# A change to a kernel

A Trainium2 kernel in raw Bass. Each change is traced through the code before it is run; then its result is given, and at the end why.

## The inputs

From the reference program:

~~~python
D_MODEL = 1024
BATCH = 1
SEQ = 512
DEPTH = 2
GRID_W = 64
CTX_LEN = 256
HEAD_DIM = 64
ROPE_THETA = 10000.0
Q_BLOCK = 128
MLA_HEADS = 8
MLA_Q_RANK = 256
MLA_KV_RANK = 128
MLA_NOPE = 64
MLA_ROPE = 32
MLA_V = 64
SWA_HEADS = 8
SWA_KV_HEADS = 2
SWA_GROUP = SWA_HEADS // SWA_KV_HEADS
WINDOW = 128
DIFF_HEADS = D_MODEL // (2 * HEAD_DIM)
D_FF = 2816
ALPHA = (2 * DEPTH) ** 0.25
BETA = (8 * DEPTH) ** -0.25
LN_EPS = 1e-5
RMS_EPS = 1e-6
NEG_INF = -1e30
N_EVEN = (DEPTH + 1) // 2
N_ODD = DEPTH // 2
EVEN_Q_SIZES = (MLA_Q_RANK, SWA_HEADS * HEAD_DIM)
EVEN_KV_SIZES = (MLA_KV_RANK, MLA_ROPE, SWA_KV_HEADS * HEAD_DIM, SWA_KV_HEADS * HEAD_DIM)
EVEN_Q_COLS = sum(EVEN_Q_SIZES)
EVEN_IN = EVEN_Q_COLS + sum(EVEN_KV_SIZES)
EVEN_OUT = MLA_HEADS * MLA_V + SWA_HEADS * HEAD_DIM
DIFF_QK_COLS = DIFF_HEADS * 2 * HEAD_DIM
ODD_IN = 3 * DIFF_QK_COLS
ODD_OUT = DIFF_HEADS * 2 * HEAD_DIM
DEPTH_2 = 1
SSM_WIDTH = D_MODEL // 2
SSM_GROUP = 16
SSM_STATE = 64
DT_MIN = 1e-3
def setup_inputs(seed=0):
    out = dict(first_inputs(seed))
    for name, value in second_inputs(seed + 1).items():
        if name != "x":
            out[name + "_2"] = value
    return out
def setup_inputs(seed=0):
    import zlib
    import numpy as np
    out = dict(_drawn_inputs(seed))
    spreads = {}
    factors = {'b_mod': 7.227,
     'ln1_g': 2.992,
     'ln1_b': 2.835,
     'ln2_g': 3.077,
     'ffn_conv_b': 8.0,
     'mla_q_norm': 8.0,
     'mla_w_qb': 5.814,
     'mla_kv_norm': 8.0,
     'swa_sink': 31.842,
     'diff_lam_q1': 8.0,
     'diff_lam_k1': 5.751,
     'diff_lam_q2': 38.0,
     'diff_lam_k2': 64.0,
     'diff_subln_g': 64.0,
     'mix_norm_g_2': 2.919,
     'ssm_lam_re_2': 200.0,
     'q_norm_g_2': 29.467,
     'k_norm_g_2': 30.691,
     'cmp_pe_2': 12.269,
     'ffn_norm_g_2': 13.573,
     'ln2_b': 4.091,
     'ssm_lam_im_2': 42.776,
     'ssm_b_re_2': 57.928,
     'ssm_b_im_2': 57.464,
     'ssm_c_re_2': 57.408,
     'ssm_c_im_2': 57.296,
     'ssm_log_dt_2': 44.368}
    for name, (base, spread) in spreads.items():
        noise = np.random.default_rng([zlib.crc32(name.encode()), seed]).standard_normal(out[name].shape)
        drawn = base * np.exp(spread * noise) if base else spread * noise
        out[name] = jnp.asarray(drawn.astype(out[name].dtype))
    for name, factor in factors.items():
        out[name] = (out[name] * factor).astype(out[name].dtype)
    return out
~~~

## The kernel

This version passes the check below. Parts that the changes do not touch are left out, as marked.

~~~python
import math
from contextlib import ExitStack
import numpy as np
import concourse.bass as bass
from concourse import mybir
F32 = mybir.dt.float32
F32R = mybir.dt.float32r
I32 = mybir.dt.int32
ALU = mybir.AluOpType
ACT = mybir.ActivationFunctionType
AX_X = mybir.AxisListType.X
P = 128
D = 1024
KD = D // P
S, L = 512, 256
T = S + L
# ... lines 17 to 19 left out
HD = 64
MLA_H, NOPE, ROPE = 8, 64, 32
MLA_D = NOPE + ROPE
SWA_H, KV_H = 8, 2
DIFF_H = 8
# ... lines 25 to 28 left out
SSM_G, SSM_P, SSM_W = 32, 64, 16
SSM_T = SSM_G * SSM_P // P
CMP_BLOCK = 32
# ... lines 32 to 37 stand in the diff
HALF = 12
PLAIN = ("mod", "w_qb", "w_kvb", "cmp1", "cmp2")
PS_RING = 4
ALL = ((0, S, 0), (S, L, 1))
# ... lines 42 to 58 left out
def mod1_chunks(half, m, down=False):
    if down:
        step = HALF - 1 + m if half == 0 else None
    else:
        step = m - 1 if half == 0 else m - 1 + KD
# ... lines 64 to 73 left out
HEAD_OF = [p + 4 * t for p in range(4) for t in range(2)]
STEP = 4
CHUNKS = S // STEP
TURNED_AT = {14: (3, 2), 15: (1,), 17: (0,)}
EARLY = 2 * KD
def mod_steps():
    steps, given = [], {0: EARLY, 1: 0}
    def step(where, layer, n):
# ... lines 82 to 89 stand in the diff
        for down, tiles_ in ((False, ms), (True, range(KD if half == 0 else 0))):
            for m in tiles_:
                if mod1_chunks(half, m, down):
                    step(("ffn", half, down, m), 1, len(mod1_chunks(half, m, down)))
    step(("ffn", 1, True, 0), 1, 0)
# ... lines 95 to 102 stand in the diff
    for key in IN2:
        w += [("in2",) + key] + [chunk for at, chunk in CMP_AT if at == key]
    for m in range(KD):
        w += [("mg", m, b) for b in range(3)] + [("glu", m), ("ycy", m)]
    w += [("mix2", m) for m in range(KD)] + ff_chunks(2)
    return w
def chunk_floats(key):
    if key[0] == "down" and key[4] == 1:
# ... lines 111 to 116 stand in the diff
          ("lam", 4 * HD), ("subln", 1), ("mix_g", 8), ("ffn_g", 8), ("lam_re", 16), ("lam_im", 16),
          ("log_dt", 16), ("ssm_d", 4), ("conv2", 12), ("qn", 1), ("kn", 3), ("pe", 32), ("sel", 2)]
CONSTS = [("ident", 128), ("rot64", 128), ("rot32", 32), ("cos64", S), ("sin64", S),
          ("before", 128), ("after", 128), ("ones", 1), ("cmp_mask", 64),
          ("head_rows", 8), ("m1024", 128), ("m64", 128)]
def columns(table):
    at, out = 0, {}
# ... lines 124 to 129 left out
def build(nc, io, known):
# ... lines 131 to 133 left out
    s_index = {k: n for n, k in enumerate(splits)}
    msteps = mod_steps()
    m_index = {where: n for n, (where, _, _) in enumerate(msteps)}
    with ExitStack() as ctx:
        def sb(name, shape, dt=F32):
            return ctx.enter_context(nc.sbuf_tensor(name, shape, dt))
        X = sb("X", [P, KD, T])
# ... lines 141 to 144 left out
        Y = sb("Y", [P, Y_N])
        HS = nc.alloc_sbuf_tensor_at("HS", [P, H_N], F32R, offset=h_at)
# ... lines 147 to 160 left out
        PS = [PSA[:, i, :] for i in range(PS_RING)] + [PSF[:, 3584:4096], PSF[:, 3072:3584],
                                                       PSF[:, 512:1024], PSF[:, 1536:2048],
                                                       PSF[:, 2560:3072]]
        PAIR_T = PSF[:, 2048:3584]
        def const(name, rows=slice(0, P)):
            a, n = C_AT[name]
            return C[rows, a:a + n]
        def par(name, lo=0, n=None, rows=slice(0, P)):
            a, m = P_AT[name]
            return PR[rows, a + lo:a + lo + (m - lo if n is None else n)]
# ... lines 171 to 182 left out
        weights_split = sem("weights_split")
# ... lines 184 to 189 left out
        rope32_landed = sem("rope32_landed")
# ... lines 191 to 211 left out
        low_rank_normed = sem("low_rank_normed")
        low_rank_squared = sem("low_rank_squared")
# ... lines 214 to 225 left out
        rope_done = sem("rope_done")
# ... lines 227 to 237 left out
        psum_filled = [sem(f"psum_filled{i}") for i in range(len(PS))]
        psum_drained = [sem(f"psum_drained{i}") for i in range(len(PS))]
# ... lines 240 to 242 left out
        def one(name, key=None):
            given[name] = given.get(name, 0) + 1
            known[name, key] = given[name]
            return 1
        def value(name, key=None):
            return known.get((name, key), 1)
        def take(key, at=None):
            if at is None:
                given["jobs"] = given.get("jobs", -1) + 1
                at = given["jobs"] % PS_RING
            given["slot", at] = given.get(("slot", at), 0) + 1
            known["job", key] = (at, given["slot", at])
        def slot(key):
            return known.get(("job", key), (0, 1))[0]
        def turn(key):
            return known.get(("job", key), (0, 1))[1]
# ... lines 259 to 262 left out
        def w_last_job(key, *chunk):
            known["chunk", w_index[chunk]] = ("job", key)
# ... lines 265 to 284 left out
        def part(buf, at, *dims):
            n = int(np.prod(dims))
            v = buf[:, at:at + n]
            if len(dims) == 1:
                return v
            names = "abcd"[:len(dims)]
            return v.rearrange(f"p ({' '.join(names)}) -> p {' '.join(names)}",
                               **dict(zip(names, dims)))
        HT2 = part(HS, 0, 2, KD, T)
# ... lines 294 to 301 stand in the diff
        PTSWA = part(Y, 16 * T, 2, 2 * T)
        QA = part(Y, 20 * T, 2, T)
        KVA = part(Y, 22 * T, T)
        KR = part(Y, 23 * T, T)
# ... lines 306 to 316 left out
        MEANS = {T: part(Y, 16896, P), S: HTMP[:, 0, S:S + P]}
        ROOTS = {T: part(Y, 17024, P), S: HTMP[:, 0, S + P:T]}
        ROOTS2, MIX_SUM = HTMP[:, 1, S:S + P], HTMP[:, 1, S + P:T]
        SQUARES = {"ln1_0": (part(Y, 10240, KD, S), part(Y, 8192, KD, L)),
# ... lines 321 to 325 left out
        for m, at, rest in ((4, 0, 7680), (5, 2048, 8192), (6, 4096, 8704), (7, 10240, 17664)):
# ... lines 327 to 333 left out
        for chunk, buf, at in ((("up", 0, 1), YS, 12288), (("gate", 0, 2), YS, 14336),
                               (("diff_in", 3), YS, 10240), (("diff_in", 4), YS, 12288),
                               (("up", 1, 1), HS, 8192), (("gate", 1, 2), HS, 10240),
                               (("in2", "u", 3), YS, 0), (("in2", "cb", 0), YS, 2048),
                               (("up", 2, 1), YS, 16384), (("gate", 2, 2), YS, 12288)):
# ... lines 339 to 384 left out
        BP = {3: BB, 2: part(H32, 8192, 2, SSM_T, 32), 1: part(H32, 9216, 2, SSM_T, 32)}
# ... lines 386 to 389 left out
        NP = [part(Y, at, 1024) for at in (8192, 9216, 10240, 14848)]
# ... lines 391 to 449 left out
        HOME_FREE = {"ln1_0": lambda k: 0, "ln2_0": lambda k: 6 if k > 2 else 4, "ln1_1": lambda k: 4,
                     "ln2_1": lambda k: 5 if k > 3 else 4, "ffn_norm": lambda k: 5 if k > 3 else 4}
        REST_FREE = {"ln2_0": lambda k: KD - 1, "ln2_1": lambda k: 7 if k > 3 else 6,
                     "ffn_norm": lambda k: 7 if k > 3 else 6}
        block = ctx.enter_context(nc.Block())
        SWA_UNITS = [("swa", p, i) for p in range(SWA_H // 2) for i in range(6)]
        MLA_UNITS = [("mla", p, i) for p in range(MLA_H // 2) for i in range(6)]
# ... lines 457 to 463 stand in the diff
        def key_tiles(u):
            kind, h, i = u
# ... lines 466 to 501 left out
        def _(sp):
# ... lines 503 to 514 left out
            for c in range(3, len(wplan)):
                if c == W_RING:
                    sp.dma_start(C[:], io["consts"]).then_inc(consts_landed, 16)
                if c >= W_RING:
                    before = wplan[c - W_RING]
                    if before in s_index:
                        sp.wait_ge(weights_split, s_index[before] + 1)
# ... lines 522 to 529 left out
        def _(pe):
# ... lines 531 to 541 left out
            def parts(chunk, cols=P):
                home = split_home(s_index[chunk])
                k = chunk_floats(chunk) // cols
                return home[:, :, 0:k * cols].rearrange("p a (k c) -> p a k c", c=cols)
            def products(out, w, x, first, last):
                mm(out, w[0], x[0], first, False)
                mm(out, w[0], x[1], False, False)
                return mm(out, w[1], x[0], False, last)
            def tile(key, chunk, src, rngs, K=KD, k0=0, release=True, at=None, between=None):
                pe.wait_ge(weights_split, s_index[chunk] + 1)
                w = parts(chunk)
                take(key, at)
                if turn(key) > 1:
                    pe.wait_ge(psum_drained[slot(key)], turn(key) - 1)
                ps = PS[slot(key)]
                for k in range(K):
                    for lo, n, _ in rngs:
                        ins = products(ps[:, lo:lo + n], (w[:, 0, k0 + k], w[:, 1, k0 + k]),
                                       (src[:, 0, k, lo:lo + n], src[:, 1, k, lo:lo + n]),
                                       k == 0, k == K - 1)
                    if k == K - 1:
                        ins.then_inc(psum_filled[slot(key)], 1)
                    if between:
# ... lines 565 to 584 stand in the diff
                    ins = mm(out[g:g + 32, :], silu_c[:, k, :], w[:, k, :], k < 4, k >= 4)
                return ins
            def early_products(q):
                key = ("early", q, "products")
# ... lines 589 to 594 left out
            def early_sums(q):
# ... lines 596 to 599 left out
                pe.wait_ge(psum_drained[slot(("early", q, "products"))], turn(("early", q, "products")))
# ... lines 601 to 603 left out
            def mod_matmuls(n, ps):
                sums, products = mod_columns(n)
# ... lines 606 to 625 left out
            def first_tiles(jobs, name, src, rngs, between=None):
                ws = []
                for key, chunk in jobs:
                    pe.wait_ge(weights_split, s_index[chunk] + 1)
# ... lines 630 to 645 left out
            def mean(key, name, tiles, rngs, ready=None):
                def rhs(k, lo, n):
                    return tiles(k)[:, lo:lo + n]
                take(key)
                if turn(key) > 1:
                    pe.wait_ge(psum_drained[slot(key)], turn(key) - 1)
                ps = PS[slot(key)]
                K = ready[1]
                for k in range(K):
                    ready[0](k)
                    for lo, n, _ in rngs:
                        ins = mm(ps[:, lo:lo + n], const(name), rhs(k, lo, n), k == 0, k == K - 1)
                ins.then_inc(psum_filled[slot(key)], 1)
            def first_tiles_of(jobs, name, src, rngs, between, last=1):
# ... lines 660 to 663 left out
                for r, (lo, n, _) in enumerate(rngs):
                    for k in range(KD):
                        pe.wait_ge(input_ready, value("input_ready", (name, r, k)))
                        for (key, chunk), w in zip(jobs, ws):
                            if r == k == 0:
                                pe.wait_ge(weights_split, s_index[chunk] + 1)
# ... lines 670 to 687 left out
            def column_sums(key, what, r, ks):
                lo, n, _ = norm_ranges(key)[r]
                q = n // 4
                for k in ks:
                    if k == 0:
                        fixed((key, what, r), 5)
                    if what == "mean":
                        tile_ = made_by(key, r, k)
                        pe.wait_ge(psum_drained[slot(tile_)], turn(tile_))
                        src = X[:, k, lo:lo + n]
                    else:
                        pe.wait_ge(squared, value("squared", (key, r, k)))
                        src = SQUARES[key][r][:, k, :]
# ... lines 701 to 712 left out
            def spread(key, what, r):
# ... lines 714 to 716 left out
                if what == "mean":
                    pe.wait_ge(psum_drained[5], turn((key, "mean", r)))
# ... lines 719 to 764 left out
            def rotate(key, src, name="rot64", rows=slice(0, P)):
                take((key, "rot"))
                if turn((key, "rot")) > 1:
                    pe.wait_ge(psum_drained[slot((key, "rot"))], turn((key, "rot")) - 1)
                ps = PS[slot((key, "rot"))]
                mm(ps[rows, 0:S], const(name, rows), src, True, True).then_inc(psum_filled[slot((key, "rot"))], 1)
            def pair_attention(units, score, values):
# ... lines 772 to 785 left out
                def transposes(u, n):
# ... lines 787 to 791 left out
                    for t in range(2):
                        pe.wait_ge(psum_drained[slot((u, "scores", t))], turn((u, "scores", t)))
                        rows = pair_rows(u, n, t)
# ... lines 795 to 798 left out
                def output(u, n):
# ... lines 800 to 806 left out
                    tiles = key_tiles(u)
# ... lines 808 to 833 left out
            def down_tile(key, chunks, ms, rngs, n, wait=False, release=True, at=None, between=None):
# ... lines 835 to 837 left out
                for c, chunk in enumerate(chunks):
                    pe.wait_ge(weights_split, s_index[chunk] + 1)
# ... lines 840 to 899 left out
            def early_modulation(k):
                if k % 2 == 0 and k < 6:
                    early_sums(k // 2 + 1)
                elif k % 2 and k < 5:
                    early_products(k // 2 + 2)
            first_tiles([(key, ("even_in", n)) for n, key in enumerate(EVEN_JOBS[:3])], "even", HT2, ALL,
                        early_modulation)
# ... lines 907 to 942 stand in the diff
            wq = [W[:, w_slot("w_qb", k), 0:768] for k in range(2)]
            for h in range(MLA_H):
                project(("qm", h), lambda k: wq[k][:, h * MLA_D:(h + 1) * MLA_D], 2,
# ... lines 946 to 951 stand in the diff
            for h in range(MLA_H):
                project(("km", h), lambda k: w[:, h * HD:(h + 1) * HD], 1,
                        lambda k, lo, n: KVA[:, lo:lo + n], ALL, slice(0, HD))
                pe.wait_ge(psum_drained[slot(("qm", h))], turn(("qm", h)))
                rotate(("qm", h), QM[64:96, h, 0:S], "rot32", slice(64, 96))
# ... lines 957 to 964 left out
            pe.wait_ge(rope_done, value("rope_done", ("qm", MLA_H - 1)))
# ... lines 966 to 972 left out
            def mix0_tile(m, r, between):
                tile(("mix0", r, m), ("mix0", m), HT2, ALL[r:r + 1], release=r == 1 and m < 3, at=m % 3,
                     between=between)
# ... lines 976 to 1012 left out
            for g in range(2):
                for c in range(4):
                    chunk = ("diff_in", 16 + 4 * g + c)
                    pe.wait_ge(weights_split, s_index[chunk] + 1)
                    w = parts(chunk, S)
                    for t in range(6):
# ... lines 1019 to 1029 left out
                        if g and c == 3 and t in (3, 4):
                            if t == 3:
                                for what in ("dq", "dk"):
                                    pe.wait_ge(rope_done, value("rope_done", (what, 7)))
# ... lines 1034 to 1414 left out
        def _(act):
            def link(ins):
                n = steps["act_step"] = steps["act_step"] + 1
                ins.then_inc(act_step, 1)
                act.wait_ge(act_step, n)
            def copy_out(key, dst, rows=slice(0, P), lo=0, n=T, scale=1.0, func=ACT.Copy):
                act.wait_ge(psum_filled[slot(key)], turn(key))
                ps = PS[slot(key)]
                act.activation(dst, ps[rows, lo:lo + n], func, scale=scale).then_inc(psum_drained[slot(key)], 1)
            def root(key, dst, n, which, scale=1.0, rows=slice(0, P)):
                act.wait_ge(psum_filled[slot(key)], turn(key))
                ps = PS[slot(key)]
                act.activation(dst, ps[rows, 0:n], ACT.Sqrt, bias=eps[rows, which:which + 1],
                               scale=scale).then_inc(psum_drained[slot(key)], 1)
# ... lines 1429 to 1437 left out
            def more_weights(chunk):
                for n in parts_due(steps["rounded"], chunk):
                    round_weights(n)
# ... lines 1441 to 1446 left out
            def norm_of(key):
# ... lines 1448 to 1532 left out
                for k in range(KD + 1):
# ... lines 1534 to 1538 left out
                    if k in EXTRA_AT[key]:
                        last = made_by(key, 1, KD - 1)
                        act.wait_ge(psum_filled[slot(last)], turn(last))
# ... lines 1542 to 1556 left out
            def pair_attention(units):
                for n in range(len(units) + 1):
                    if n < len(units):
                        u = units[n]
                        w = len(key_tiles(u)) * P + (u[0] == "swa")
                        top, sums, _ = pair_stat(n)
                        for t in range(2):
                            key = (u, "scores", t)
                            act.wait_ge(row_max, value("row_max", (u, t)))
                            if u[0] == "mla" and 2 * n + t >= 3:
                                m = n - 2 + t
                                act.wait_ge(psum_filled[slot((units[m], "turned"))], turn((units[m], "turned")))
                            act.activation(pair_rows(u, n, t)[:, 0:w], PS[slot(key)][:, 0:w], ACT.Exp,
                                           bias=top[:, t:t + 1], accum_out=sums[:, t:t + 1])\
                                .then_inc(psum_drained[slot(key)], 1)
                    if n >= 1:
                        u = units[n - 1]
                        w = len(key_tiles(u)) * P
                        if n >= 3:
                            turned_read(act, units[n - 3])
                        act.wait_ge(psum_filled[slot((u, "turned"))], turn((u, "turned")))
                        act.activation(pair_turned(u, n - 1)[:, 0:2 * w], PAIR_T[:, 0:2 * w], ACT.Copy)\
                            .then_inc(psum_drained[slot((u, "turned"))], 1)
            def feed_forward(f, n):
                for half, ms in halves():
# ... lines 1582 to 1585 left out
                    for m in ms:
# ... lines 1587 to 1591 left out
                        if f < 2:
                            act.activation(gc, ps[:, 0:n], ACT.Identity,
                                           scale=par("conv_w", f * 66 + 22 + m, 1),
                                           bias=par("conv_b", f * 22 + m, 1)).then_inc(gate_begun, one("gate_begun", (f, m)))
# ... lines 1596 to 1632 left out
            act.wait_ge(input_ready, value("input_ready", ("even", KD - 1)))
            act.dma_start(Y[:, 25 * T:25 * T + 2 * S], io["rope32"]).then_inc(rope32_landed, 16)
            for n, key in enumerate(EVEN_JOBS):
                what, m = key[0], key[-1]
                if what == "qa":
                    act.wait_ge(psum_filled[slot(key)], turn(key))
                    act.activation(SQ[:, m, :], PS[slot(key)][:, 0:T], ACT.Square).then_inc(low_rank_squared, one("low_rank_squared", m))
                    copy_out(key, QA[:, m, :])
                elif what == "qs":
                    copy_out(key, QS[:, m, :], scale=HD ** -0.5)
                elif what == "kva":
# ... lines 1644 to 1664 stand in the diff
                copy_out(("km", h), KM[0:HD, h, :], slice(0, HD))
            for m in range(6):
                copy_out(("vm", m), VM[:, m, :], n=512)
            more_weights(("w_kvb",))
            pair_attention(MLA_UNITS)
# ... lines 1670 to 1681 left out
            def keep_values(g, j):
                key = ("dv", g, j)
                act.wait_ge(psum_filled[slot(key)], turn(key))
                act.activation(VD[:, 2 * j:2 * j + 2, g * S:(g + 1) * S],
                               PS[slot(key)][:].rearrange("p (t c) -> p t c", t=2),
                               ACT.Copy).then_inc(psum_drained[slot(key)], 1)
# ... lines 1688 to 1724 left out
            last = ("head_sum", DIFF_H - 1)
            act.wait_ge(psum_drained[slot(last)], turn(last))
            act.activation(stat[:, 96:128], stat[:, 96:128], ACT.Sqrt, scale=1.0 / P)\
                .then_inc(head_rooted, one("head_rooted"))
            for h in range(DIFF_H):
                act.wait_ge(psum_drained[slot(("head_inverse", h))], turn(("head_inverse", h)))
                act.activation(HS2[:, 0, h, :], OD[:, h, :], ACT.Copy).then_inc(input_rounded, one("input_rounded", ("head", h)))
# ... lines 1732 to 1757 left out
            def keep_kernels():
# ... lines 1759 to 1761 left out
                for r in range(4):
                    rows = slice(32 * r, 32 * r + 32)
# ... lines 1764 to 1778 left out
            def hidden_values():
                key = ("hidden", 1)
                act.wait_ge(psum_filled[slot(key)], turn(key))
                for m in range(2):
                    src = PS[slot(key)][:, 32 * m:32 * m + 32].rearrange("p (g c) -> p g c", g=2)
# ... lines 1784 to 1873 left out
        def _(pool):
            def link(ins):
                n = steps["pool_step"] = steps["pool_step"] + 1
                ins.then_inc(pool_step, 1)
                pool.wait_ge(pool_step, n)
# ... lines 1879 to 1894 left out
            pool.memset(eps[:, 1:2], RMS_EPS).then_inc(constants_set, one("constants_set"))
            pool.wait_ge(condition_ready, value("condition_ready"))
# ... lines 1897 to 1902 stand in the diff
            scale_normed("diff", "mix1", S)
            scale_normed(1, ("down", 1), S)
# ... lines 1905 to 1917 left out
            last = ("down", 1, 0, KD - 1)
            pool.wait_ge(b_bar, value("b_bar", 0))
            pool.wait_ge(psum_filled[slot(last)], turn(last))
# ... lines 1921 to 1923 left out
        def _(dve):
            def link(ins):
                n = steps["dve_step"] = steps["dve_step"] + 1
                ins.then_inc(dve_step, 1)
                dve.wait_ge(dve_step, n)
            tt, ts, stt = dve.tensor_tensor, dve.tensor_scalar, dve.scalar_tensor_tensor
# ... lines 1930 to 1937 left out
            def modulation(where):
                n = m_index[where]
                key, now = ("mods", n), msteps[n][2]
                sums, products = mod_columns(n)
# ... lines 1942 to 1954 left out
            def split_weights(n):
# ... lines 1956 to 1958 left out
                tt(home[:, 1, 0:f], W[:, c % W_RING, 0:f], home[:, 0, 0:f].bitcast(F32), ALU.subtract)\
                    .then_inc(weights_split, 1)
                steps["split"] = n + 1
            def more_weights(chunk):
                for n in parts_due(steps["split"], chunk):
                    split_weights(n)
# ... lines 1965 to 1982 left out
            def rope(key, dst, rows=slice(0, P), tab="64", tmp=None):
                tmp = ROT[:, 0:S] if tmp is None else tmp
                cos, sin = ((const("cos64", rows), const("sin64", rows)) if tab == "64"
                            else (ROPE32[rows, 0, :], ROPE32[rows, 1, :]))
                dve.wait_ge(psum_filled[slot((key, "rot"))], turn((key, "rot")))
                ps = PS[slot((key, "rot"))]
                tt(tmp[rows], ps[rows, 0:S], sin, ALU.mult).then_inc(psum_drained[slot((key, "rot"))], 1)
                link(tt(dst, dst, cos, ALU.mult))
                tt(dst, dst, tmp[rows], ALU.add).then_inc(rope_done, one("rope_done", key))
                dve.wait_ge(rope_done, value("rope_done", key))
# ... lines 1993 to 2019 left out
            def norm_of(key, gate, after=None):
# ... lines 2021 to 2045 left out
                def centre(r, ks):
                    lo, n, _ = ranges[r]
                    dve.wait_ge(psum_filled[spread_at(r)], turn((key, "spread", "mean", r)))
# ... lines 2049 to 2054 left out
                def inverse(r):
                    q = ranges[r][1] // 4
                    root = ROOTS[n_all][:, 0:q]
                    dve.wait_ge(psum_drained[5], turn((key, "var", r)))
                    dve.reciprocal(root, root).then_inc(inverted, one("inverted", (key, r)))
# ... lines 2060 to 2065 left out
                    stt(total, PS[8][:, q:2 * q], 2.0, total, ALU.mult, ALU.add).then_inc(psum_drained[8], 1)
                    dve.wait_ge(psum_drained[8], turn((key, "mix", r)))
                    tt(total, total, root, ALU.mult).then_inc(mix_sums, one("mix_sums", r))
# ... lines 2069 to 2101 left out
                def rest(r, k):
                    lo, n, _ = ranges[r]
                    if r == 0 and key in REST_FREE:
                        last = made_by(key, 1, REST_FREE[key](k))
                        dve.wait_ge(psum_filled[slot(last)], turn(last))
# ... lines 2107 to 2156 left out
                        centre(1, (2 * k - 12, 2 * k - 11))
                normalise(0, during)
                if not EXTRA_AT[key]:
# ... lines 2160 to 2166 stand in the diff
                    tile_, at = first_tile + u[1], slice((u[2] - 1) * P, (u[2] + 1) * P)
                    plain, hi, lo = HT32[:, 1, tile_, at], HT2[:, 0, tile_, at], HT2[:, 1, tile_, at]
                    ps = PS[slot(key)]
# ... lines 2170 to 2174 left out
                for n in range(len(units) + 3):
# ... lines 2176 to 2185 left out
                                ins = dve.tensor_copy(ps[:, w:w + 1], par("sink", 2 * u[1] + t, 1))
# ... lines 2187 to 2201 left out
                    if 1 <= n <= len(units):
                        u = units[n - 1]
                        for t in range(2):
# ... lines 2205 to 2210 stand in the diff
                for half, ms in halves():
                    def activation_rest(m):
# ... lines 2213 to 2291 left out
            def next_inputs(j):
                src, dst = BP[j + 1], BP[j]
# ... lines 2294 to 2381 left out
            for q in range(4):
                early_sums(q)
                dve.wait_ge(x_landed[q], 16)
                for k in (2 * q, 2 * q + 1):
                    modulate(0, 0, ALL, k, "even")
                for k in (2 * q, 2 * q + 1):
# ... lines 2388 to 2419 stand in the diff
            norm_of("ln1_0", lambda m, s: MOD[:, 0, 16 + m, s:s + 1], (0, 1))
            feed_forward(0, ALL)
# ... lines 2422 to 2443 left out
            for n in range(len(units) + 6):
# ... lines 2445 to 2462 left out
                if 1 <= n <= len(units):
# ... lines 2464 to 2470 left out
                    stt(p0, p1, ratio, p0, ALU.mult, ALU.add).then_inc(rows_normalised, one("rows_normalised", u))
            dve.wait_ge(head_rooted, value("head_rooted"))
            dve.reciprocal(stat[:, 96:128], stat[:, 96:128]).then_inc(head_inverted, one("head_inverted"))
# ... lines 2474 to 2496 left out
            def in2(key):
# ... lines 2498 to 2503 left out
                elif what in ("kc", "vc"):
# ... lines 2505 to 2507 left out
                    for half in range(2):
                        rows = slice(64 * half, 64 * half + 64)
                        pe_ = par("pe", 16 * which, 16, rows).unsqueeze(2).broadcast_to((64, 16, 16))
                        for g in range(2):
                            of = slice(64 * g, 64 * g + 64)
                            src = ps[of, 0:S].rearrange("p (b j s) -> p j b s", b=16, s=2)[:, :, :, half]
# ... lines 2514 to 2624 left out
                    dve.tensor_reduce(FOLD, const("ident").rearrange("p (g c) -> p c g", g=4), AX_X, ALU.add)\
# ... lines 2626 to 2634 left out
            for g in range(2):
                rows, cols_ = slice(HD * g, HD * g + HD), slice(16 * g, 16 * g + 16)
# ... lines 2637 to 2668 left out
            for n in range(len(NSA_UNITS) + 6):
                if n in (6, 8, 10):
                    more_weights(("in2", "vg", (n - 6) // 2))
                if n < len(NSA_UNITS):
# ... lines 2673 to 2675 left out
                    both = PS[slot(key)].rearrange("p (t c) -> p t c", t=2)
# ... lines 2677 to 2682 left out
                if 2 <= n < len(NSA_UNITS) + 2:
# ... lines 2684 to 2691 left out
                    for t in range(2):
                        rows = NP[(n - 2) % 4][:, t * S:t * S + w]
# ... lines 2694 to 2746 left out
def tiles(a):
    return a.reshape(-1, P, a.shape[-1]).transpose(1, 0, 2)
def column(v):
    return v.reshape(-1, P).T
def pack_weights(i):
    def cols(w, at, n=P):
        return tiles(w[:, at:at + n])
    def by_pair(w, n):
        return np.concatenate([w[:, n * h:n * h + n] for h in HEAD_OF], 1)
    def one(key):
        what = key[0]
        if what == "mod":
# ... lines 2759 to 2773 stand in the diff
            w = i["mla_w_kvb"][0].reshape(P, MLA_H, 2, HD)
            return np.concatenate([w[:, :, 0].reshape(P, -1), w[:, :, 1].reshape(P, -1)], 1)
        if what == "diff_in" and key[1] >= 16:
            g, c = divmod(key[1] - 16, 4)
# ... lines 2778 to 2784 stand in the diff
                return cols(i["ffn_w_" + what][f], P * m)
            return cols(i["ffn_w_gate_up_2"][0], (D_FF if what == "up" else 0) + P * m)
# ... lines 2787 to 2791 left out
        if what == "in2":
# ... lines 2793 to 2799 left out
            if name == "vg":
                both = tiles(np.concatenate([w[:, 2944:3072], w[:, 3200:3328], by_pair(w[:, 3328:3352], 3)], 1))
# ... lines 2802 to 2819 left out
    for n, key in enumerate(plan):
# ... lines 2821 to 2823 left out
def pack_params(i):
    def states(v):
        return v.reshape(SSM_T, P).T
    def rows(v, n=1):
        return np.broadcast_to(v.reshape(1, -1), (P, v.size))
    cols = {
        "c": np.stack([column(i["c"][0]), column(i["c_ctx"])], 2),
        "b_mod": np.concatenate([column(i["b_mod"][0]), column(i["b_mod"][1])], 1),
# ... lines 2832 to 2838 stand in the diff
        "mix_g": column(i["mix_norm_g_2"][0]), "ffn_g": column(i["ffn_norm_g_2"][0]),
        "lam_re": states(i["ssm_lam_re_2"][0]), "lam_im": states(i["ssm_lam_im_2"][0]),
        "log_dt": states(np.repeat(i["ssm_log_dt_2"][0], SSM_P)),
        "ssm_d": column(i["ssm_d_2"][0]),
        "conv2": np.concatenate([column(i["conv_w_2"][0, j]) for j in range(3)], 1),
# ... lines 2844 to 2849 left out
        cols[n] = np.concatenate([column(i[n][0]), column(i[n][1])], 1)
# ... lines 2851 to 2859 left out
def constants():
    c = {"ident": np.eye(P)}
    pos = np.arange(S)
    def rope(dim):
        q = dim // 4
        f = np.float32(10000.0) ** (-np.arange(q, dtype=np.float32) / np.float32(q))
        ar = (pos // GRID_W).astype(np.float32)[:, None] * f
        ac = (pos % GRID_W).astype(np.float32)[:, None] * f
        cos = np.concatenate([np.cos(ar)] * 2 + [np.cos(ac)] * 2, 1).T
        sin = np.concatenate([-np.sin(ar), np.sin(ar), -np.sin(ac), np.sin(ac)], 1).T
        perm = np.zeros((dim, dim))
        for m in range(dim):
            perm[m + q if (m // q) % 2 == 0 else m - q, m] = 1
        return cos, sin, perm
# ... lines 2874 to 2890 left out
    return np.concatenate([c[n] for n, _ in CONSTS], 1).astype(np.float32), rope32.reshape(P, -1)
# ... lines 2892 to 2914 left out
~~~

## The check

Each version is built for the chip and then run in the instruction-level simulator with its race detector on. The run must end, and the outputs must be finite and agree with the reference within bounds. A version can fail by a data race, a semaphore race, a deadlock, NaN or inf, wrong values, a read of memory that it has not written, or a refusal by the build. The simulator fills memory that was never written with NaN and refuses most reads of bytes that still belong to an earlier tile.

## Change 1, to the kernel above

~~~diff
--- before.py
+++ after.py
@@ -32,6 +32,7 @@
 N_CMP = S // CMP_BLOCK
 NSA_H = 8
 VG_N = 2 * P + 3 * NSA_H
+VR_N = P + ROPE
 CHUNK = 1024
 W_RING = 4
 R_RING = 3
@@ -82,8 +83,8 @@
         a = given[layer]
         given[layer] += n
         steps.append((where, layer, range(a, a + n)))
-    for n in range(9):
-        step(("even", n), 0, 1)
+    for n in range(7):
+        step(("even", n), 0, 1 if n < 5 else 2)
     for n in range(1, 24):
         step(("swa", n), 0, 1)
     for half, ms in halves():
@@ -95,8 +96,10 @@
     return steps
 def plan_weights():
     w = [("even_in", 0), ("even_in", 1)]
-    for n in range(2, 11):
+    for n in range(2, 7):
         w += [("even_in", n), ("mod", 0, EARLY + n - 2)]
+    w += [("even_in", 7), ("even_in", 8)] + [("mod", 0, EARLY + n) for n in (5, 6)]
+    w += [("even_in", 9)] + [("mod", 0, EARLY + n) for n in (7, 8)]
     w += [("mod", 0, n) for n in range(EARLY + 9, 48)] + [("w_qb", 0), ("w_qb", 1), ("w_kvb",)]
     w += [("mix0", m) for m in range(KD)] + ff_chunks(0)
     w += [("diff_in", n) for n in range(24)] + [("mix1", m) for m in range(KD)] + ff_chunks(1)
@@ -111,6 +114,8 @@
         return ((HALF if key[2] == 0 else MF - HALF) - 8) * P
     if key[0] == "in2" and key[1] == "vg":
         return VG_N * (3 if key[2] < 2 else 2)
+    if key in (("even_in", 7), ("even_in", 8)):
+        return 4 * VR_N
     return {"w_qb": 768, "cmp2": 384}.get(key[0], CHUNK)
 PARAMS = [("c", 16), ("b_mod", 96), ("ln1_g", 16), ("ln1_b", 16), ("ln2_g", 16), ("ln2_b", 16),
           ("conv_w", 2 * 3 * MF), ("conv_b", 2 * MF), ("q_norm", 2), ("kv_norm", 1), ("sink", 8),
@@ -294,8 +299,8 @@
         HS2 = part(HS, 0, 2, KD, S)
         HT32 = part(H32, 0, 2, KD, T)
         QS = part(Y, 0, 4, T)
-        KS = part(Y, 4 * T, KV_H, T)
-        VS = part(Y, 6 * T, 6, P)
+        KS = part(Y, 4 * T, 1, T)
+        VS = part(Y, 5 * T, 6, VR_N)
         SQ = part(Y, 7 * T, 3, T)
         RST = part(Y, 10 * T, 2, T)
         PSWA = part(Y, 12 * T, 4, T)
@@ -457,7 +462,7 @@
         DIFF_UNITS = [("diff", h, i) for h in range(DIFF_H) for i in range(4)]
         NSA_UNITS = [("nsa", p, i, b) for p in range(NSA_H // 2) for i in range(4) for b in range(2)]
         EVEN_JOBS = ([("qa", 0), ("qa", 1)] + [("qs", m) for m in range(4)]
-                     + [("kva",), ("kr",), ("ks", 0), ("ks", 1), ("vs",)])
+                     + [("ks", 0), ("vs",), ("kva",)])
         def head_at(n, lag):
             h = (n - lag) // 4
             return h if (n - lag) % 4 == 0 and 0 <= h < DIFF_H else None
@@ -565,20 +570,22 @@
                         between(k)
                 if release:
                     w_last_job(key, *chunk)
-            def token_major(key, chunk, src, tiles, n):
-                pe.wait_ge(weights_split, s_index[chunk] + 1)
-                w = parts(chunk, n)
+            def shared_values(key):
+                chunks = [("even_in", 7), ("even_in", 8)]
+                pe.wait_ge(weights_split, s_index[chunks[1]] + 1)
+                w = [parts(chunk, VR_N) for chunk in chunks]
                 take(key)
                 if turn(key) > 1:
                     pe.wait_ge(psum_drained[slot(key)], turn(key) - 1)
-                ps = PS[slot(key)]
-                for t in tiles:
+                for t in range(6):
+                    at = (t // 3) * S + (t % 3) * VR_N
                     for k in range(KD):
-                        x = [src[:, a, k, t * P:(t + 1) * P] for a in range(2)]
-                        ins = products(ps[:, t * n:(t + 1) * n], x, (w[:, 0, k], w[:, 1, k]),
+                        x = [HT2[:, a, k, t * P:(t + 1) * P] for a in range(2)]
+                        ins = products(PS[slot(key)][:, at:at + VR_N], x, (w[k // 4][:, 0, k % 4], w[k // 4][:, 1, k % 4]),
                                        k == 0, k == KD - 1)
                 ins.then_inc(psum_filled[slot(key)], 1)
-                w_last_job(key, *chunk)
+                for chunk in chunks:
+                    w_last_job(key, *chunk)
             def products_of(out, w):
                 for k in range(KD):
                     g = 32 * (k % 4)
@@ -907,36 +914,37 @@
             pe.wait_ge(consts_landed, 16)
             pe.wait_ge(psum_drained[slot(("early", 3, "sums"))], turn(("early", 3, "sums")))
             modulation(("even", 0))
-            for n in range(3, 11):
+            for n in range(3, 9):
                 key, last = EVEN_JOBS[n], EVEN_JOBS[n - 1]
                 if key == ("vs",):
-                    token_major(key, ("even_in", n), HT2, range(6), P)
+                    shared_values(key)
                 else:
-                    tile(key, ("even_in", n), HT2, ALL)
+                    tile(key, ("even_in", n if n < 7 else 9), HT2, ALL)
                 modulation(("even", n - 2))
-                if last[0] in ("qs", "ks", "kr"):
+                if last[0] in ("qs", "ks"):
                     pe.wait_ge(psum_drained[slot(last)], turn(last))
-                    if last[0] == "kr":
-                        rotate(last, KR[64:96, 0:S], "rot32", slice(64, 96))
-                    else:
-                        rotate(last, (QS if last[0] == "qs" else KS)[:, last[1], 0:S])
+                    rotate(last, (QS if last[0] == "qs" else KS)[:, last[1], 0:S])
                 if n == 7:
                     pe.wait_ge(low_rank_squared, value("low_rank_squared", 1))
                     mean(("qa_ms",), "m1024", lambda k: SQ[:, k, :], ALL, (lambda k: None, 2))
-                if n == 8:
-                    pe.wait_ge(low_rank_squared, value("low_rank_squared", 2))
-                    mean(("kva_ms",), "m1024", lambda k: SQ[:, 2, :], ALL, (lambda k: None, 1))
             pe.wait_ge(psum_drained[slot(("vs",))], turn(("vs",)))
             for m in range(4):
                 pe.wait_ge(rope_done, value("rope_done", ("qs", m)))
-            for g in range(KV_H):
-                pe.wait_ge(rope_done, value("rope_done", ("ks", g)))
+            pe.wait_ge(rope_done, value("rope_done", ("ks", 0)))
             def swa_score(u, t, j, n):
                 _, p, i = u
                 r = slice(HD * t, HD * t + HD)
-                return QS[r, p, i * P:(i + 1) * P], KS[r, p // 2, j * P:(j + n) * P]
+                return QS[r, p, i * P:(i + 1) * P], KS[r, 0, j * P:(j + n) * P]
             pair_attention(SWA_UNITS, swa_score,
-                           lambda u, t, j: VS[:, j, (u[1] // 2) * HD:(u[1] // 2 + 1) * HD])
+                           lambda u, t, j: VS[:, j, t * HD:(t + 1) * HD])
+            pe.wait_ge(low_rank_squared, value("low_rank_squared", 2))
+            mean(("kva_ms",), "m1024", lambda k: SQ[:, 2, :], ALL, (lambda k: None, 1))
+            take(("kr",))
+            if turn(("kr",)) > 1:
+                pe.wait_ge(psum_drained[slot(("kr",))], turn(("kr",)) - 1)
+            for t in range(6):
+                ins = pe.transpose(PS[slot(("kr",))][0:96, t * P:(t + 1) * P], VS[:, t, HD:VR_N], const("ident"))
+            ins.then_inc(psum_filled[slot(("kr",))], 1)
             pe.wait_ge(low_rank_normed, value("low_rank_normed", 0))
             for k in range(2):
                 pe.wait_ge(weights_landed[w_slot("w_qb", k)], w_turn("w_qb", k))
@@ -946,6 +954,8 @@
                         lambda k, lo, n: QA[:, k, lo:lo + n], ALL, slice(0, MLA_D))
             for k in range(2):
                 w_last_job(("qm", MLA_H - 1), "w_qb", k)
+            pe.wait_ge(psum_drained[slot(("kr",))], turn(("kr",)))
+            rotate(("kr",), KR[64:96, 0:S], "rot32", slice(64, 96))
             pe.wait_ge(low_rank_normed, value("low_rank_normed", 1))
             pe.wait_ge(weights_landed[w_slot("w_kvb")], w_turn("w_kvb"))
             w = W[:, w_slot("w_kvb"), :]
@@ -1644,21 +1654,22 @@
                     act.wait_ge(psum_filled[slot(key)], turn(key))
                     act.activation(SQ[:, 2, :], PS[slot(key)][:, 0:T], ACT.Square).then_inc(low_rank_squared, one("low_rank_squared", 2))
                     copy_out(key, KVA)
-                elif what == "kr":
-                    copy_out(key, KR[64:96, :], slice(64, 96))
                 elif what == "ks":
                     copy_out(key, KS[:, m, :])
                 else:
-                    copy_out(key, Y[:, 6 * T:7 * T])
-                if n < 10:
-                    more_weights(("even_in", n))
-                if 2 <= n < 10:
-                    more_weights(("mod", 0, EARLY + n - 2))
+                    act.wait_ge(psum_filled[slot(key)], turn(key))
+                    act.activation(VS.rearrange("p (a t) c -> p a (t c)", a=2),
+                                   PS[slot(key)].rearrange("p (a c) -> p a c", a=2)[:, :, 0:3 * VR_N],
+                                   ACT.Copy).then_inc(psum_drained[slot(key)], 1)
+                if n < 8:
+                    more_weights(("even_in", n if n < 7 else 8))
+                if 2 <= n < 8:
+                    more_weights(("mod", 0, msteps[m_index["even", n - 2]][2][-1]))
                 if n == 7:
                     root(("qa_ms",), RST[:, 0, :], T, 1, 4.0)
-                if n == 8:
-                    root(("kva_ms",), RST[:, 1, :], T, 1, 8.0)
             pair_attention(SWA_UNITS)
+            root(("kva_ms",), RST[:, 1, :], T, 1, 8.0)
+            copy_out(("kr",), KR[64:96, :], slice(64, 96))
             for h in range(MLA_H):
                 copy_out(("qm", h), QM[0:MLA_D, h, :], slice(0, MLA_D), scale=MLA_D ** -0.5)
             for h in range(MLA_H):
@@ -1897,6 +1908,7 @@
             scale_residual("even", "mix0", T)
             pool.wait_ge(rope_done, value("rope_done", ("kr",)))
             pool.wait_ge(psum_filled[slot(("qm", 0))], turn(("qm", 0)))
+            pool.wait_ge(low_rank_normed, value("low_rank_normed", 1))
             pool.tensor_copy(KM[64:96, :, :], KR[64:96, :].unsqueeze(1).broadcast_to((32, MLA_H, T))).then_inc(shared_key_spread, one("shared_key_spread"))
             pool.wait_ge(shared_key_spread, value("shared_key_spread"))
             scale_normed(0, ("down", 0), T)
@@ -2160,7 +2172,7 @@
                     weights_up_to(EXTRA[key][1])
                 inverse(1)
                 normalise(1, lambda k: None)
-            def pair_attention(units, first_tile):
+            def pair_attention(units, first_tile, between=None):
                 def keep_output(u):
                     key = out_job(u)
                     dve.wait_ge(psum_filled[slot(key)], turn(key))
@@ -2205,6 +2217,8 @@
                             dve.wait_ge(psum_drained[slot((u, "scores", t))], turn((u, "scores", t)))
                         _, sums, inverse = pair_stat(n - 1)
                         dve.reciprocal(inverse, sums).then_inc(sums_inverted, one("sums_inverted", u))
+                    if between:
+                        between(n)
             def feed_forward(f, rngs):
                 n = T if rngs is ALL else S
                 gate = None if f == 2 else lambda m, s: MOD[:, f, 40 + m, s:s + 1]
@@ -2388,32 +2402,35 @@
                     input_rest("even", k, T)
             dve.wait_ge(consts_landed, 16)
             mid = slice(64, 96)
-            for n in range(11):
-                if n < 10:
-                    more_weights(("even_in", n))
+            for n in range(9):
+                if n < 8:
+                    more_weights(("even_in", n if n < 7 else 8))
                 if n >= 2:
                     ring_modulation(("even", n - 2))
-                if 2 <= n < 10:
-                    more_weights(("mod", 0, EARLY + n - 2))
+                if 2 <= n < 8:
+                    more_weights(("mod", 0, msteps[m_index["even", n - 2]][2][-1]))
                 last = EVEN_JOBS[n - 1]
                 if n >= 3 and last[0] in ("qs", "ks"):
                     rope(last, (QS if last[0] == "qs" else KS)[:, last[1], 0:S])
-                elif n >= 3 and last[0] == "kr":
-                    dve.wait_ge(rope32_landed, 16)
-                    rope(last, KR[mid, 0:S], mid, "32")
-                if n == 8:
+            def norm_queries(n):
+                if n == 1:
                     dve.wait_ge(psum_drained[slot(("qa_ms",))], turn(("qa_ms",)))
-                    link(dve.reciprocal(RST[:, 0, :], RST[:, 0, :]))
-                    for m in range(2):
-                        ins = stt(QA[:, m, :], QA[:, m, :], par("q_norm", m, 1), RST[:, 0, :], ALU.mult, ALU.mult)
-                    ins.then_inc(low_rank_normed, one("low_rank_normed", 0))
-                if n == 9:
-                    dve.wait_ge(psum_drained[slot(("kva_ms",))], turn(("kva_ms",)))
-                    link(dve.reciprocal(RST[:, 1, :], RST[:, 1, :]))
-                    stt(KVA, KVA, par("kv_norm"), RST[:, 1, :], ALU.mult, ALU.mult).then_inc(low_rank_normed, one("low_rank_normed", 1))
-            pair_attention(SWA_UNITS, 4)
+                if 1 <= n <= 6:
+                    piece = RST[:, 0, (n - 1) * P:n * P]
+                    link(dve.reciprocal(piece, piece))
+                if n in (7, 8):
+                    m = n - 7
+                    ins = stt(QA[:, m, :], QA[:, m, :], par("q_norm", m, 1), RST[:, 0, :], ALU.mult, ALU.mult)
+                    if m:
+                        ins.then_inc(low_rank_normed, one("low_rank_normed", 0))
+            pair_attention(SWA_UNITS, 4, norm_queries)
+            dve.wait_ge(psum_drained[slot(("kva_ms",))], turn(("kva_ms",)))
+            link(dve.reciprocal(RST[:, 1, :], RST[:, 1, :]))
+            stt(KVA, KVA, par("kv_norm"), RST[:, 1, :], ALU.mult, ALU.mult).then_inc(low_rank_normed, one("low_rank_normed", 1))
+            dve.wait_ge(rope32_landed, 16)
             for h in range(MLA_H):
                 rope(("qm", h), QM[mid, h, 0:S], mid, "32")
+            rope(("kr",), KR[mid, 0:S], mid, "32")
             more_weights(("w_kvb",))
             pair_attention(MLA_UNITS, 0)
             dve.wait_ge(residual_scaled, value("residual_scaled", "mix0"))
@@ -2759,15 +2776,17 @@
             return cols(i["w_mod"][key[1]], P * key[2])
         if what == "even_in":
             w, n = i["ab_w_in"][0], key[1]
-            if n < 7:
+            w = np.concatenate([w[:, 0:256], by_pair(w[:, 256:768], HD), w[:, 768:]], 1)
+            if n < 2:
                 return cols(w, P * n)
-            if n == 7:
-                out = np.zeros((D, P), w.dtype)
-                out[:, 64:96] = w[:, 896:928]
-                return tiles(out)
-            if n < 10:
-                return tiles(np.concatenate([w[:, 928 + 64 * (n - 8):992 + 64 * (n - 8)]] * 2, 1))
-            return cols(w, 1056)
+            if n < 6:
+                return cols(w, P * n)
+            if n == 6:
+                return cols(w, 928)
+            if n == 9:
+                return cols(w, 768)
+            both = tiles(np.concatenate([w[:, 1056:1184], w[:, 896:928]], 1))
+            return both[:, 4 * (n - 7):4 * (n - 7) + 4]
         if what == "w_qb":
             return i["mla_w_qb"][0][P * key[1]:P * key[1] + P]
         if what == "w_kvb":
@@ -2778,7 +2797,10 @@
             return cols(i["diff_w_in"][0], 2 * D + S * g, S)[:, 2 * c:2 * c + 2]
         if what in ("mix0", "mix1", "mix2", "diff_in"):
             name = {"mix0": "ab_w_out", "mix1": "diff_w_out", "mix2": "w_out_2", "diff_in": "diff_w_in"}[what]
-            return cols(i[name][0], P * key[1])
+            w = i[name][0]
+            if what == "mix0":
+                w = np.concatenate([w[0:512], by_pair(w[512:1024].T, HD).T], 0)
+            return cols(w, P * key[1])
         if what in ("gate", "up"):
             f, m = key[1:]
             if f < 2:
@@ -2832,7 +2854,7 @@
         "conv_w": np.concatenate([column(i["ffn_conv_w"][f, j]) for f in range(2) for j in range(3)], 1),
         "conv_b": np.concatenate([column(i["ffn_conv_b"][f]) for f in range(2)], 1),
         "q_norm": column(i["mla_q_norm"][0]), "kv_norm": column(i["mla_kv_norm"][0]),
-        "sink": rows(i["swa_sink"][0]),
+        "sink": rows(i["swa_sink"][0][HEAD_OF]),
         "lam": np.concatenate([rows(i[n][0]) for n in ("diff_lam_q1", "diff_lam_k1", "diff_lam_q2",
                                                        "diff_lam_k2")], 1),
         "subln": column(i["diff_subln_g"][0]),
~~~

### Trace

Step 1. Hunks in order.
- `VR_N = P + ROPE` = 160.
- `mod_steps`: 7 "even" steps, the last two of two mod chunks each.
- `plan_weights`: even_in 0 to 9, with 7 and 8 adjacent.
- `chunk_floats`: 640 floats for even_in 7 and 8.
- Layout: KS becomes one T row at 4T; VS becomes `[6, 160]` at 5T.
- `EVEN_JOBS`: 9 jobs, ending ks, vs, kva.
- `shared_values` replaces `token_major`.
- PE even loop: shorter; kva_ms and the kr transposes move after SWA, and the kr rotate moves after the qm projections.
- ACT: vs copy reshaped; kva_ms root and kr copy move after SWA.
- Pool: one added wait on low_rank_normed.
- DVE: `between` hook, query norm inside SWA, kva norm and kr rope after it.
- Packing: heads reordered by pair for the q columns, mix0 rows and sink.

Step 2. Space for VS and KS. KS spans 3072 to 3840. VS spans 3840 to 3840+960 = 4800. SQ begins at 7T = 5376. There is no overlap, so this closes on the `part(Y, 7 * T, 3, T)` line.

Step 3. PSUM for `shared_values`. `at = (t // 3) * S + (t % 3) * VR_N`: t=0 gives 0, t=2 gives 320..480, t=3 gives 512, t=5 gives 832..992. Each output stays inside one 512-float bank. The groups run one after another, so the next group's first matmul clears bits only of finished sums; the Trainium skill (PSUM) says only bits are cleared, not data. The ACT copy reads `[:, :, 0:480]` of two halves of 512 and writes 2 × 480 floats, which matches VS.

Step 4. Split weights for vs and kva. The PE waits for `s_index[chunks[1]] + 1`, which covers even_in 7 as well because splits count in plan order. Contraction index k uses `w[k // 4][:, :, k % 4]`, and the packing gives `both[:, 4 * (n - 7):...+4]`, so halves agree. Who splits even_in 9? The loops call `more_weights` up to ("even_in", 8); the old ones called it up to 9 while 10 existed, so one even_in chunk is left to the look-ahead in both. The body of `parts_due` is left out.

Step 5. Values and heads. `HEAD_OF` is 0,4,1,5,2,6,3,7, so pair p holds heads p and p+4, and t selects the KV head. `KS[r, 0, ...]` with r = 64t and `VS[:, j, t*HD:(t+1)*HD]` agree with that. The sink uses the same order, and so do the mix0 rows. The kr transpose takes VS columns 64..160, so the 32 rope columns land at PSUM rows 64..96, which `copy_out(("kr",), KR[64:96, :], slice(64, 96))` reads. Outputs t=0..5 are 128 wide, with 3 and 4 meeting at the bank edge 512. The numbers fit.

Step 6. Query norm in SWA. For n=1, DVE waits for the qa_ms root; n=1..6 invert 128 columns each, each linked; n=7 and 8 scale QA, and the second increments low_rank_normed to 1. The loop runs to len(units)+3 = 27 trips, so all eight happen. The PE waits for value 1 before the qm projections. The kva scale takes it to 2, both on DVE in order.

Step 7. Does anything still read SQ, RST or VS when later tiles arrive? kva_ms and the transposes precede qm on the PE, whose matmuls complete in program order, and ACT writes QM after filled waits. The pool's spread into KM now waits for low_rank_normed at 2, so it follows the last read of RST. The addresses of QM and KM are left out.

Step 8. Could kva_ms meet a late reader of PAIR_T or of an output bank, since ring slots 2 and 3 overlay them? The end of the PE's `pair_attention` is left out, so this stays undecided.

Step 9. The moved kr rotation against the ring. The PE after SWA: kva_ms, kr, qm0..qm7, then `rotate(("kr",), ...)`, then for each h `project(("km", h), ...)` followed by `rotate(("qm", h), ...)`. `rotate` calls `take((key, "rot"))` with no `at`, so it uses `given["jobs"] % PS_RING`, with PS_RING = 4. Call kr's rotation job i. If `project` takes ring slots too: km0 = i+1, qm0 rot = i+2, km1 = i+3, qm1 rot = i+4. Slot (i+4) % 4 is kr's slot, with turn one higher. If `project` takes none, qm3's rotation is i+4 instead; the body of `project` is left out, and the result is the same kind.

Step 10. When is kr's rotation drained? Only in `rope`, by `tt(tmp[rows], ps[rows, 0:S], sin, ALU.mult).then_inc(psum_drained[slot((key, "rot"))], 1)`. DVE now runs
`for h in range(MLA_H): rope(("qm", h), ...)` and only afterwards `rope(("kr",), KR[mid, 0:S], mid, "32")`.
Trip h=0: DVE waits for qm0's rotation in slot (i+2) % 4; the PE fills it, DVE drains it and finishes. Trip h=1: DVE waits `psum_filled[slot(("qm",1),"rot")] >= turn`, where turn is kr's turn + 1. The PE, before that matmul, runs `pe.wait_ge(psum_drained[slot], turn - 1)`, which needs kr's drain. DVE cannot reach kr's rope before h=1..7.

Step 11. Could another increment satisfy either wait? The drained count for that slot sits at kr's turn − 1, since earlier users are drained once each and kr's rotation has a single drain. The filled count sits at kr's turn, one below DVE's need. ACT drains only qm and km copies in other slots, and km2 would follow qm1's rotation on the PE. The pool waits on rope_done of kr, also behind the cycle. Nothing breaks it. In the old order kr's rope stood in the even loop shortly after its rotation, so the slot came free there.

Step 12. Weighing. The PE waits for DVE to drain kr's slot, and DVE waits for the PE to fill that same slot for a later query rotation; this holds on every schedule. The SWA hand-over in step 8 is only possible and rests on unseen lines. The forecast is that the run stops in the MLA key projections, with the PE and DVE waiting on each other.

Verdict before the run: it deadlocks (chance of passing: 4 in 100).

### Result

The version deadlocked.

~~~text
DeadlockException: Deadlock detected!
simulate(): machine quiescent with 32 timeline(s) still parked — deadlock:
  core 0 I-157: parked on SemWait { wait: SyncWait { sync_type: semaphore, id: 173, ant_name: Some("psum_filled2"), wait_mode: sem_ge_imm, wait_value: Some(38), wait_reg: None }, receive_overhead_ns: 0 }
  core 0 I-18319: parked on SemWait { wait: SyncWait { sync_type: semaphore, id: 172, ant_name: Some("psum_filled1"), wait_mode: sem_ge_imm, wait_value: Some(34), wait_reg: None }, receive_overhead_ns: 8 }
  core 0 I-21183: parked on SemWait { wait: SyncWait { sync_type: semaphore, id: 156, ant_name: Some("rope_done"), wait_mode: sem_ge_imm, wait_value: Some(14), wait_reg: None }, receive_overhead_ns: 8 }
  core 0 I-21887: parked on SemWait { wait: SyncWait { sync_type: semaphore, id: 171, ant_name: Some("psum_filled0"), wait_mode: sem_ge_imm, wait_value: Some(34), wait_reg: None }, receive_overhead_ns: 7 }
[cut]
~~~

## Trying a fix

Steps 9 to 11 found it. With kr's rotation as turn 33 of slot 0, qm1's is turn 34: DVE's `psum_filled0` at 34. ACT's `psum_filled1` at 34 is km2; the pool's `rope_done` at 14 is kr. PE's wait is cut. DVE must drain kr first.

~~~diff
--- before.py
+++ after.py
@@ -2429,7 +2429,7 @@
             stt(KVA, KVA, par("kv_norm"), RST[:, 1, :], ALU.mult, ALU.mult).then_inc(low_rank_normed, one("low_rank_normed", 1))
             dve.wait_ge(rope32_landed, 16)
+            rope(("kr",), KR[mid, 0:S], mid, "32")
             for h in range(MLA_H):
                 rope(("qm", h), QM[mid, h, 0:S], mid, "32")
-            rope(("kr",), KR[mid, 0:S], mid, "32")
             more_weights(("w_kvb",))
             pair_attention(MLA_UNITS, 0)
~~~

DVE drains slot 0 in the order in which PE fills it, so qm1's rotation can start. The kva scale still precedes, and kr's rotation waits on nothing that DVE does later. `rope_done` for kr becomes 6 and for qm7 14, so PE's wait still covers all. The pool may spread keys sooner, but holds for `low_rank_normed`. A fault beyond the MLA projections, hidden by the stop, is the remaining risk. Chance of passing: 85 in 100.

The patched version passed the check.

The pass confirms that draining kr's rotation first ends the deadlock, and that no second fault showed in the simulator; the patched version was not run on a chip. The patch cures the fault and keeps the rest of change 1. The qm ropes now wait behind kr's. Giving slot 0 to qm1 and slot 1 to km2 assumes that the left-out `project` takes ring slots, which is likely. Moving the PE's kr rotation behind the qm rotations is another place to mend; it was not tried.

## Why change 1 failed

A ring slot comes free only when its user is drained, so the engine that drains a rotation must not first wait for work that the PE issues only after it takes that slot again. Before the change, kr's rope stood in the even loop, soon after its rotation and ahead of every qm rope. The waits are real semaphore waits in the code, and the Trainium skill (hangs) names unsatisfiable waits as a cause, so a chip would hang too (not run).

The trace in hindsight. The forecast was right, and steps 9 to 11 decided it. One clause of step 11 is too wide: if `project` takes ring slots, qm0 and qm4 stood in kr's slot in earlier turns, so not all of ACT's qm drains were in other slots. They are among the earlier users that the step counts, and its conclusion holds. Step 9 covered both cases of the left-out `project`; the fault does not depend on which holds. Steps 4, 7 and 8 rested on left-out lines. The patched version keeps the lines that they discuss and passed, so the simulator raised nothing about the hand-over after SWA that step 8 left open. No second fault was named as certain.

To carry over. When a change moves a producer or its consumer around a shared ring of PSUM slots, compare the order in which the PE takes the slots with the order in which the draining engine releases them. A drain queued behind a wait for the next taker of its slot, or for anything that the PE issues after that taker, deadlocks.
